# A change to a kernel

A Trainium2 kernel in raw Bass. Each change is traced through the code before it is run; then its result is given, and at the end why.

## The inputs

From the reference program:

~~~python
D_MODEL = 1024
BATCH = 1
SEQ = 256
DEPTH = 2
HEAD_DIM = 64
FOX_HEADS = 4
DIL_HEADS = 4
FOX_W = FOX_HEADS * HEAD_DIM
DIL_W = DIL_HEADS * HEAD_DIM
SSD_HEADS = 8
SSD_HEAD_DIM = 64
SSD_INNER = SSD_HEADS * SSD_HEAD_DIM
SSD_GROUPS = 2
SSD_HPG = SSD_HEADS // SSD_GROUPS
SSD_STATE = 128
SSD_CONV = 4
SSD_CHUNK = 128
SSD_CONV_CH = SSD_INNER + 2 * SSD_GROUPS * SSD_STATE
MIX_WIDTH = FOX_W + DIL_W + SSD_INNER
PROJ_SIZES = (FOX_W, FOX_W, FOX_W, FOX_HEADS, DIL_W, DIL_W, DIL_W, SSD_INNER, SSD_CONV_CH, SSD_HEADS)
IN_PROJ = sum(PROJ_SIZES)
Q_BLOCK = 128
DIL_CONFIGS = ((128, 1), (512, 4), (2048, 16))
ROPE_THETA = 500000.0
ROPE_DIM = HEAD_DIM // 4
MEM_LEN = 256
XA_HEADS = 4
XA_HEAD_DIM = D_MODEL // XA_HEADS
N_GROUPS = 4
EXPERTS_PER_GROUP = 8
N_EXPERTS = N_GROUPS * EXPERTS_PER_GROUP
TOP_K = 2
EXPERT_FF = 512
MOE_BLOCK = 128
EPS = 1e-6
kernel_name = "hybrid_fox_dilated_ssd_hmoe"
~~~

The reference program's inputs, by name, type and shape:

~~~text
x: float32 [1, 256, 1024]
mem: float32 [1, 256, 1024]
norm1_g: float32 [2, 1024]
w_in: float32 [2, 1024, 3084]
fox_fgate_b: float32 [2, 4]
fox_qn_g: float32 [2, 64]
fox_kn_g: float32 [2, 64]
dil_qn_g: float32 [2, 64]
dil_kn_g: float32 [2, 64]
ssd_conv_w: float32 [2, 4, 1024]
ssd_conv_b: float32 [2, 1024]
ssd_dt_bias: float32 [2, 8]
ssd_A_log: float32 [2, 8]
ssd_D: float32 [2, 8]
ssd_norm_g: float32 [2, 512]
w_out: float32 [2, 1024, 1024]
norm2_g: float32 [2, 1024]
mem_norm_g: float32 [2, 1024]
xa_wq: float32 [2, 1024, 1024]
xa_wkv: float32 [2, 1024, 2048]
xa_qn_g: float32 [2, 256]
xa_kn_g: float32 [2, 256]
xa_wo: float32 [2, 1024, 1024]
norm3_g: float32 [2, 1024]
router_wg: float32 [2, 1024, 4]
router_bg: float32 [2, 4]
router_we: float32 [2, 1024, 32]
router_be: float32 [2, 32]
exp_w1: float32 [2, 32, 1024, 512]
exp_w3: float32 [2, 32, 1024, 512]
exp_w2: float32 [2, 32, 512, 1024]
~~~

## The kernel

This version passes the check below. Parts that the changes do not touch are left out, as marked.

~~~python
from collections import namedtuple
from contextlib import ExitStack
import concourse.bass as bass
from concourse import mybir
F32 = mybir.dt.float32
I32 = mybir.dt.int32
ALU = mybir.AluOpType
ACT = mybir.ActivationFunctionType
AX = mybir.AxisListType
P = 128
DEPTH, S, D = 2, 256, 1024
NT = S // P
KC = D // P
# ... lines 14 to 16 left out
NE, FF = 32, 512
QUAD = 4
CAP = P // QUAD
NQ = NE // QUAD
# ... lines 21 to 24 left out
T_FV, T_FF, T_DQK, T_DV, T_Z, T_W = 512, 768, 780, 1292, 1548, 2060
# ... lines 26 to 35 left out
for _n, _w in (("ident", P), ("tri", 3 * P), ("causal", 2 * P), ("dilated", 3 * P), ("cos", NT * 8),
               ("sin", NT * 8), ("pair", 2), ("slots", CAP), ("caps", 8), ("down", NE)):
# ... lines 38 to 40 left out
SLOTS = 6
UNIT = 4096
# ... lines 43 to 47 left out
MOE_UNITS = 12
MOE_TURNS = MOE_UNITS // SLOTS
SPARE_UNITS = (6, 7, 8, 9, 10)
HEAD_ORDER = (6, 7, 8, 0, 1, 2, 3, 9, 4, 5, 10, 11)
RING = []
for _l in range(DEPTH):
    RING += [("dense", _l, _u) for _u in DENSE[_l]]
    RING += [("moe", _l, 0, _n) for _n in range(MOE_UNITS) if _n not in SPARE_UNITS]
    RING += [("moe", _l, _q, _n) for _q in range(1, NQ) for _n in range(MOE_UNITS)]
# ... lines 57 to 66 stand in the diff
IN_FIRST, IN_THEN = ("fv", "fqk"), [("dqk", "z0", "z1", "dv"), ("dqk",)]
XBC_FIRST = [4, 2]
HEADS = [(fam, h) for fam in ("fox", "dil") for h in range(NH)]
BETWEEN = [[[("kv", 0, 0)], [("kv", 0, 1)], [("dT", 0), ("dT", 1), ("kT", 0, 0), ("kv", 1, 0)],
            [("kT", 0, 1), ("kv", 1, 1)], [("kT", 1, 0), ("kv", 2, 0)], [("kT", 1, 1), ("kv", 2, 1)],
# ... lines 72 to 92 left out
def list_jobs(l):
    def two(name, t):
        return [(name, t, 0), (name, t, 1)]
    jobs = [("hT1", t, i) for i in range(2) for t in range(NT)]
    jobs += [("in", n, t) for n in IN_FIRST for t in range(NT)]
# ... lines 98 to 119 left out
NB = 8
B_KV = 2
PINNED = {("hT1", 0, 0): 2, ("hT1", 1, 0): 5, ("hT1", 0, 1): 6, ("hT1", 1, 1): 7, ("rank",): 5, ("total",): 7}
def plan_banks():
    place, uses, n = {}, [0] * NB, 0
    for l in range(DEPTH):
        held = set()
        for job in list_jobs(l):
# ... lines 128 to 154 left out
SCATTER = [(t, c) for c in range(2) for t in range(NT)]
# ... lines 156 to 160 left out
def trunk(nc, a, out):
    with ExitStack() as ctx:
        def sb(name, shape, dt=F32):
            return ctx.enter_context(nc.sbuf_tensor(name, shape, dt))
        per_layer = {}
        def sem(name, n=0):
            s = ctx.enter_context(nc.semaphore(name))
            per_layer[s] = n
            return s
        def at(s, l, n):
            return l * per_layer[s] + n
        ssf = sb("ssf", [P, NT, 16])
        rg = sb("rg", [P, NT, 4, NG])
        ring = sb("ring", [P, SLOTS, UNIT])
        ahead = sb("ahead", [P, UNIT])
        keys_values = sb("keys_values", [P, KC * S + NT * D])
        X = sb("X", [P, NT, D])
# ... lines 178 to 184 left out
        half = sb("half", [P, 16])
# ... lines 186 to 216 left out
        proj, HT = view(proj_ht, 0, NT * T_W), view(proj_ht, NT * T_W, NT, KC, P)
# ... lines 218 to 224 left out
        XS = view(fox_ssd, 2 * NH * S + NT * 2 * NH * (HD + 2), NT, SI)
# ... lines 226 to 273 left out
        SELT = view(proj, 1536, S)
        assert 1792 <= PROJ_HT - UNIT
        HID = view(sq, 0, 4, P)
        HIDT = view(sq, 512, 4, P)
        SIGM = view(Yf, 0, FF)
        k_junk = (ve[0], view(Yf, FF, 512))
        YS = XS[:, :, :].rearrange("p t n -> p (t n)")
# ... lines 281 to 296 left out
        bank = [ctx.enter_context(nc.psum_tensor(f"bank{b}", [P, 512], F32)) for b in range(NB)]
        B_GATH, B_UP, B_HIDT, B_DOWN, B_SCAT = (0, 1), (3, 4), 5, (6, 7), (0, 1, 3, 4)
        B_SELT = B_DOWN[0]
        bank_full = [sem(f"bank_full{b}") for b in range(NB)]
        bank_read = [sem(f"bank_read{b}") for b in range(NB)]
        landed = [sem(f"landed{s}") for s in range(SLOTS)]
# ... lines 303 to 306 left out
        gain_in = sem("gain_in", 16)
# ... lines 308 to 337 left out
        M_ready = sem("M_ready", SH)
        y_head = sem("y_head", SH - 1)
        z_tanh = sem("z_tanh", NT)
        Y_ready = sem("Y_ready", NT)
        xmax = sem("xmax", 2 * XH)
# ... lines 343 to 348 stand in the diff
        half_set = sem("half_set")
        waits_passed = sem("waits_passed")
        def moe_sems(kind):
            return MoeSems(*(sem(kind + name) for name in MoeSems._fields))
        first, extra = moe_sems("first_"), moe_sems("extra_")
        extra_landed = [sem(f"extra_landed{s}") for s in range(SLOTS)]
        def used(s, n, k):
            return s.units_used, n * MOE_UNITS + (MOE_UNITS if s is extra else 0) + k
        def added(s, n, t, c):
# ... lines 358 to 363 stand in the diff
        def free(l, job):
            b, k = PLACE[l, job]
            return bank_read[b], k + 1
        def copied(l, job):
            b, k = PLACE[l, job]
            return bank_read[b], k + 2
        def filled(l, job):
            return bank_full[PLACE[l, job][0]]
# ... lines 372 to 381 left out
        def extra_passes(eng, l, more, quad, before=None, new_pass=None, after=None):
            with eng.If(more > 0):
                done = eng.snap(load_more(eng, 0)) if l else 0
                if before:
                    before()
                with eng.Fori(0, more) as ps:
                    if new_pass:
                        new_pass(ps)
                    with eng.Fori(0, NQ) as q:
                        quad(l, q, (ps + done) * NQ + q, extra)
                if after:
                    after((more + done) * NQ)
        def four(n, base):
            return slice(base, base + n) if isinstance(base, int) else bass.ds(base, n)
        def load_gains(eng, l):
            eng.dma_start(g_ch[:, :, :], a["gains"][l].rearrange("p (i c) -> p i c", c=KC)).then_inc(gain_in, 16)
        def small_loads(eng, l):
            def load(dst, src, done):
                eng.dma_start(dst, src).then_inc(done, 16)
# ... lines 401 to 407 left out
        def _(sp):
# ... lines 409 to 415 left out
            def slot_free(i):
                if i < SLOTS:
                    return
                kind, l, *what = RING[i - SLOTS]
                if kind == "dense":
                    sp.wait_ge(*full(l, last_use(what[0])))
                else:
                    sp.wait_ge(*used(first, l * NQ + what[0], what[1] + 1))
                alone(sp)
            def dense_load(l, unit):
                i = RING_AT["dense", l, unit]
                slot_free(i)
                w, src = dense(l, *unit)
                sp.dma_start(ring_view(i % SLOTS, w), src).then_inc(landed[i % SLOTS], 16)
            def expert_rows(l, q, n):
                name, rows, pair = ("exp_w1", "exp_w3", "exp_w2")[n // 4], n % 4 // 2, n % 2
                w = a[name][l][four(2, q * QUAD + 2 * pair)]
                return w.rearrange("e (p c) n -> p e (c n)", p=P)[:, :, rows * 2048:(rows + 1) * 2048]
            def by_expert(place):
                return place.rearrange("p (e n) -> p e n", e=2)
# ... lines 436 to 441 stand in the diff
                    if l == 0:
                        return
                    sp.wait_ge(*full(1, ("kv", 3, 1)))
                elif i == 1:
                    sp.wait_ge(*full(l, ("kv", 3, 1) if l == 0 else ("ysT", NT - 1)))
                elif i == 2:
                    sp.wait_ge(*full(l, ("ysT", NT - 1)))
                elif i == 3:
                    sp.wait_ge(*full(l, ("xo", XH - 1)))
                else:
                    sp.wait_ge(*full(l, ("router",)))
                alone(sp)
            def head_loads(l):
                for n in HEAD_ORDER:
# ... lines 456 to 460 left out
                    sp.dma_start(by_expert(spare[i]), expert_rows(l, 0, n)).then_inc(spare_in[i], 16)
            def kv_load(i):
                if i:
                    sp.wait_ge(*full(1, ("kv", i - 1, 1)))
                else:
                    sp.wait_ge(*used(first, 0, SPARE_UNITS[0] + 1))
                alone(sp)
                w, src = dense(1, "kv", i)
                sp.dma_start(view(ahead, 0, KC, w), src).then_inc(kv_in, 16)
            def extra_loads(l, q, n, s):
                sp.wait_ge(*used(s, n, 0))
                alone(sp)
                for k in range(MOE_UNITS):
                    slot = (EXTRA_AT[l] + k) % SLOTS
                    if k >= SLOTS:
                        sp.wait_ge(*used(s, n, k - SLOTS + 1))
                        alone(sp)
                    sp.dma_start(by_expert(ring[:, slot, :]), expert_rows(l, q, k)).then_inc(extra_landed[slot], 16)
            for l in range(DEPTH):
                if l == 0:
                    for t in range(NT):
                        sp.dma_start(X[:, t, :], a["x"][0, t * P:(t + 1) * P, :]).then_inc(x_in[t], 16)
                for unit in DENSE[l]:
                    dense_load(l, unit)
                    if l == 0 and unit == ("fqk", 0):
                        sp.dma_start(con[:, P:], a["const"][:, P:]).then_inc(const_in, 16)
                        small_loads(sp, 0)
                        sp.dma_start(mem_raw, a["mem"][0].rearrange("(t p) d -> p t d", p=P)).then_inc(mem_in, 16)
                        load_memT(sp)
                        sp.dma_start(g3[:, :, :], a["gain3"].rearrange("p (l c) -> p l c", c=KC)).then_inc(g3_in, 16)
                head_loads(l)
                for q in range(1, NQ):
# ... lines 493 to 496 left out
                    if q == 1:
                        more = await_more(sp, l)
                    if q == X_AFTER:
                        def ring_used():
                            sp.wait_ge(*used(first, l * NQ + X_AFTER, MOE_UNITS))
                            alone(sp)
                        def all_used(quads):
                            sp.wait_ge(*used(extra, quads, 0))
                            alone(sp)
                        extra_passes(sp, l, more, extra_loads, before=ring_used, after=all_used)
            for t, c in SCATTER:
                sp.wait_ge(*added(first, DEPTH * NQ - 1, t, c))
                alone(sp)
                cols = slice(c * 512, (c + 1) * 512)
                sp.dma_start(out[0, t * P:(t + 1) * P, cols], X[:, t, cols]).then_inc(x_out, 16)
            sp.wait_ge(x_out, 16 * len(SCATTER))
        @block.gpsimd
        def _(pool):
            nc.gpsimd.memset(half[:, :], -0.5).then_inc(half_set, 1)
            pool.wait_ge(half_set, 1)
            steps = [0]
            def rsqrt(ap, n, ready, k, done):
                pool.wait_ge(ready, k)
                alone(pool)
                nc.gpsimd.tensor_scalar(ap, ap, 1.0 / n, EPS, ALU.mult, ALU.add).then_inc(g_step, 1)
                steps[0] += 1
                pool.wait_ge(g_step, steps[0])
                nc.gpsimd.tensor_tensor(ap, ap, half[:, 0:ap.free_size()], ALU.pow).then_inc(done, 1)
# ... lines 525 to 528 left out
            for l in range(DEPTH):
# ... lines 530 to 543 left out
                for i, (n, t) in enumerate(Q_NORMS):
# ... lines 545 to 549 left out
        def _(act):
# ... lines 551 to 553 left out
            nc.scalar.activation(smax[:, 0, :], half[:, 0:NT], ACT.Square)
# ... lines 555 to 565 left out
            def take_kv(l, n, t):
# ... lines 567 to 573 left out
                act.wait_ge(*copied(l, job))
                for h in range(2):
                    part = slice(h * XD, (h + 1) * XD)
# ... lines 577 to 579 left out
            def quad(l, q, n, s):
                act.wait_ge(*used(s, n, 4))
                nc.scalar.activation(SIGM, bank[B_UP[0]][:, :], ACT.Tanh, scale=0.5).then_inc(s.up_tanh, 1)
                act.wait_ge(s.selt_full, n + 1)
                nc.scalar.copy(SELT, bank[B_SELT][:, 0:S]).then_inc(s.SELT_ready, 1)
                keys_values_at = KV_AT.get(q, ()) if s is first and l == 0 else ()
                if keys_values_at:
                    take_kv(1, *keys_values_at[0])
# ... lines 588 to 597 stand in the diff
            for l in range(DEPTH):
                def square_x(k, t):
                    nc.scalar.activation(junk(k, t), X[:, t, :], ACT.Square,
                                         accum_out=ss[:, 2 + t:3 + t]).then_inc(x_ss, 1)
                def rs_known(k, t):
                    act.wait_ge(x_rs, at(x_rs, l, NT * k + t + 1))
                for t in range(NT):
                    if l == 0:
                        act.wait_ge(x_in[t], 16)
                    else:
                        act.wait_ge(*added(first, l * NQ - 1, t, 1))
# ... lines 609 to 615 left out
                def square_heads(n, buf):
                    for t in range(NT):
                        act.wait_ge(*copied(l, ("in", n, t)))
# ... lines 619 to 655 left out
                for k in range(len(HEADS) + 1):
                    if k < KC:
                        if k >= 2:
                            act.wait_ge(conv_gated, at(conv_gated, l, k - 1))
                        else:
                            act.wait_ge(*full(l, ("fT", 1, 1)))
                            act.wait_ge(*copied(l, ("params",)))
                        act.wait_ge(*copied(l, ("xbc", k // 2)))
# ... lines 664 to 684 left out
                for h in range(SH):
# ... lines 686 to 691 left out
                    if h == 2:
# ... lines 693 to 695 left out
                        else:
                            copy_in(n, t)
                            act.wait_ge(*copied(l, (kind, n, t)))
# ... lines 699 to 711 left out
                def take_q(n, t):
                    copy_q(n, t)
                    act.wait_ge(*copied(l, ("q", n, t)))
# ... lines 715 to 747 left out
                for q in range(NQ):
                    if q == 0 and l + 1 < DEPTH:
# ... lines 750 to 752 left out
                    quad(l, q, l * NQ + q, first)
                    if q == 0 and l + 1 < DEPTH:
# ... lines 755 to 757 left out
                    if q == X_AFTER:
                        extra_passes(act, l, more, quad)
        @block.vector
        def _(dve):
# ... lines 762 to 765 left out
            dve.sem_inc(extra.units_used, MOE_UNITS)
# ... lines 767 to 778 left out
            def times_gain(parts, rs, gain):
                for h, part in enumerate(parts):
# ... lines 781 to 787 left out
                times_gain([K_tm[l][:, t, h * XD:(h + 1) * XD] for h in range(2)],
                           ssk[:, t, 2 * n:2 * n + 2], "xa_kn_g").then_inc(k_normed, 1)
            def take_kT(l, n, t):
                copy4(l, ("kT", n, t), KT[:, 4 * n:4 * n + 4, t * P:(t + 1) * P])
            def select(q, places):
# ... lines 793 to 799 stand in the diff
                    ins.then_inc(s.v_moe, 1)
                    dve.wait_ge(s.v_moe, n * V_MOE + n_steps[0])
                my_gates = gates[:, :, four(QUAD, q * QUAD)].unsqueeze(3).to_broadcast([P, NT, QUAD, CAP])
                my_gain = g3[:, l, :]
                select(q, c_("slots") if s is first else slot_no[:, :]).then_inc(s.sel_ready, 1)
                keys_at = K_NORM_AT.get(q, ()) if s is first and l == 0 else ()
                kT_at = KT_AT.get(q, ()) if s is first and l == 0 else ()
                dve.wait_ge(s.sel_ready, n + 1)
                for i in range(4):
                    dve.wait_ge(s.gath_full, n * 4 + i + 1)
                    v.tensor_tensor(XG[:, 2 * i:2 * i + 2, :],
                                    view(bank[B_GATH[i % 2]], i // 2 * 2 * P, 2, P),
                                    bc(my_gain[:, 2 * i:2 * i + 2], 2, P), ALU.mult).then_inc(s.XG_ready, 1)
                if gates_known:
                    gates_known()
                v.tensor_tensor(SELG, SEL, my_gates, ALU.mult).then_inc(s.selg_ready, 1)
                for i, t in keys_at:
                    norm_k(1, i, t)
                dve.wait_ge(s.up_tanh, n + 1)
                step(v.scalar_tensor_tensor(SIGM, SIGM, 1.0, bank[B_UP[0]][:, :], ALU.add, ALU.mult))
                dve.wait_ge(*used(s, n, 8))
                v.scalar_tensor_tensor(HID, SIGM.rearrange("p (q c) -> p c q", c=4), 0.5,
                                       bank[B_UP[1]][:, :].rearrange("p (q c) -> p c q", c=4), ALU.mult, ALU.mult
                                       ).then_inc(s.hid_ready, 1)
# ... lines 824 to 832 stand in the diff
                def transposed_x(name, gain, t):
# ... lines 834 to 843 stand in the diff
                    last = v.tensor_scalar(diag[:, t, :], ident, ss[:, 2 + t:3 + t], None, ALU.mult)
                last.then_inc(diag_ready, 1)
                dve.wait_ge(params_in, at(params_in, l, 16 * N_PARAMS))
                for t in range(NT):
                    dve.wait_ge(*copied(l, ("in", "fv", t)))
                    last = v.tensor_tensor(gate_in[:, t, :], pt[t][:, T_FF:T_FF + 12],
                                           view(row, ROWS["fox_fgate_b"][0], 12), ALU.add)
# ... lines 851 to 856 left out
                link(v.scalar_tensor_tensor(DTs[:, :, :], gate_in[:, :, NH:], 0.0, gate_e[:, :, NH:], ALU.max,
                                            ALU.add))
# ... lines 859 to 866 left out
                def sum_squares(i, buf):
                    for t in range(NT):
                        dve.wait_ge(fd_sq, at(fd_sq, l, NT * i + t + 1))
                        v.tensor_reduce(ssf[:, t, 8 * i:8 * i + 8], view(buf, 512 * t, 8, HD), AX.X, ALU.add
# ... lines 871 to 893 left out
                def take_sums():
# ... lines 895 to 897 left out
                        last = v.tensor_scalar(sums[:, b, :], bk(l, job)[:, 0:S], c_("pair")[:, b:b + 1], None,
                                               ALU.mult)
                    last.then_inc(read(l, job), 1)
                    dve.wait_ge(*copied(l, job))
# ... lines 902 to 911 left out
                def dilated_qk(t):
# ... lines 913 to 925 left out
                    v.tensor_tensor(dq[:, :, 8:16], rope[:, 2], rope[:, 3], ALU.add).then_inc(DQ_ready, 1)
                def mask_scores(k):
                    fam = HEADS[k][0]
                    for t in range(NT):
# ... lines 930 to 941 left out
                        dve.wait_ge(*copied(l, job))
                        v.tensor_scalar(smax[:, k % 2, t:t + 1], smax[:, k % 2, t:t + 1], -1.0, None, ALU.mult
                                        ).then_inc(scores, 1)
                def normalize(p, total, done):
                    link(v.reciprocal(total, total))
                    v.tensor_scalar(p, p, total, None, ALU.mult).then_inc(done, 1)
# ... lines 948 to 1001 left out
                for g in range(2):
                    dve.wait_ge(*copied(l, ("cb", g)))
# ... lines 1004 to 1016 left out
                for t in range(NT):
                    dve.wait_ge(*copied(l, ("xsT", t)))
# ... lines 1019 to 1027 left out
                    v.tensor_tensor_reduce(out=ve[l], in0=Y[:, t, :], in1=Y[:, t, :], scale=1.0, scalar=0.0,
                                           op0=ALU.mult, op1=ALU.add, accum_out=ss[:, 4 + t:5 + t]).then_inc(y_ss, 1)
# ... lines 1030 to 1034 left out
                def residual(name, n, t):
# ... lines 1036 to 1038 left out
                    v.tensor_tensor(x, x, bk(l, job)[:, :], ALU.add).then_inc(read(l, job), 1)
                    if n == 1:
                        dve.wait_ge(*copied(l, (name, 0, t)))
                        dve.wait_ge(*copied(l, (name, 1, t)))
# ... lines 1043 to 1049 left out
                for kind, *what in CROSS_DVE:
# ... lines 1051 to 1064 left out
                    else:
                        k = cross_no(*what)
                        dve.wait_ge(*copied(l, ("xs", *what)))
# ... lines 1068 to 1088 left out
                        last = v.scalar_tensor_tensor(tmp[:, t], src[:, t], top[:, t], c_("down")[:, 0:n],
                                                      ALU.is_equal, ALU.mult)
# ... lines 1091 to 1099 left out
                link(v.tensor_tensor(em[:, :, :].rearrange("p t (g e) -> p t g e", g=NG),
                                     lg[:, :, NG:].rearrange("p t (g e) -> p t g e", g=NG),
                                     rg[:, :, 2, :].unsqueeze(3).to_broadcast([P, NT, NG, EPG]), ALU.add))
                first_max(em[:, :, :], NE, m1, oh[:, 0])
                link(v.scalar_tensor_tensor(em[:, :, :], oh[:, 0], -BIG, em[:, :, :], ALU.mult, ALU.add))
                first_max(em[:, :, :], NE, m2, oh[:, 1])
                v.tensor_tensor(e21, m2, m1, ALU.subtract).then_inc(e_shift, 1)
                v.tensor_tensor(chosen[:, :, :], oh[:, 0], oh[:, 1], ALU.add).then_inc(chosen_ready, 1)
# ... lines 1108 to 1113 left out
                def gates_and_passes():
                    dve.wait_ge(g_exp, at(g_exp, l, 1))
                    link(v.tensor_reduce(g_gate, rg[:, :, 1, :], AX.X, ALU.add))
                    dve.wait_ge(e_exp, at(e_exp, l, 1))
                    link(v.tensor_scalar(p1, e21, 1.0, None, ALU.add))
# ... lines 1119 to 1123 left out
                    link(v.tensor_tensor(gates[:, :, :], gates[:, :, :], em[:, :, :], ALU.add))
                    job = ("total",)
                    dve.wait_ge(*full(l, job))
                    link(v.tensor_reduce(passes[:, 0:1], bk(l, job)[:, 0:NE], AX.X, ALU.max))
# ... lines 1128 to 1130 left out
                    link(v.tensor_reduce(passes[:, 1:2], over[:, 1:8], AX.X, ALU.add))
# ... lines 1132 to 1134 left out
                def next_places(ps):
                    dve.wait_ge(places_set[l], ps + 1)
                    alone(dve)
                    v.tensor_scalar(slot_no[:, :], slot_no[:, :], float(CAP), None, ALU.add).then_inc(places_set[l], 1)
                    dve.wait_ge(places_set[l], ps + 2)
                    alone(dve)
                for q in range(NQ):
                    if l == 0 and q == 1:
# ... lines 1143 to 1149 stand in the diff
                        extra_passes(dve, l, more, quad, before=first_places, new_pass=next_places)
        @block.tensor
        def _(pe):
            def mm(dst, lhsT, rhs, start=True, stop=True):
                return nc.tensor.matmul(dst, lhsT, rhs, start=start, stop=stop)
            def transposes(l, job, srcs, last_wait=lambda eng: None):
                pe.wait_ge(*free(l, job))
                last_wait(pe)
                for i, src in enumerate(srcs):
                    last = nc.tensor.transpose(bk(l, job)[0:src.shape[1], i * P:i * P + src.shape[0]], src,
                                               ident[0:src.shape[0], 0:src.shape[0]])
                last.then_inc(filled(l, job), 1)
            def arrived(l, unit):
# ... lines 1163 to 1177 stand in the diff
                        pe.wait_ge(extra_landed[slot], (n * MOE_TURNS + i // SLOTS + 1) * 16)
                        u = ring[:, slot, :]
                    elif q == 0 and i in SPARE_UNITS:
                        k = SPARE_UNITS.index(i)
                        pe.wait_ge(spare_in[k], at(spare_in[k], l, 16))
                        u = spare[k]
                    else:
                        k = RING_AT["moe", l, q, i]
                        pe.wait_ge(landed[k % SLOTS], (k // SLOTS + 1) * 16)
                        u = ring[:, k % SLOTS, :]
                    return u.rearrange("p (e c n) -> p e c n", e=2, n=width)
                def landed_rows(matrix, rows, width):
                    return [landed_unit(4 * matrix + 2 * rows + pair, width) for pair in range(2)]
                keys_values_at = KV_AT.get(q, ()) if s is first and l == 0 else ()
                def make_kv(i, t):
                    pe.wait_ge(MT_ready, at(MT_ready, 1, 1))
                    pe.wait_ge(kv_in, (i + 1) * 16)
                    tile_job(1, ("kv", i, t), view(ahead, 0, KC, 512), t, MT)
# ... lines 1196 to 1198 left out
                def gather(piece):
                    for c in range(2):
                        col = (piece // 2 * 2 + c) * P
                        for t in range(NT):
                            last = mm(bank[B_GATH[piece % 2]][:, col:col + P], H[:, t, 2 * piece + c, :],
# ... lines 1204 to 1207 left out
                for i in range(8):
# ... lines 1209 to 1212 left out
                    for c in range(2):
                        k = i % 4 * 2 + c
                        for e in range(QUAD):
                            r = slice(CAP * e, CAP * (e + 1))
                            last = mm(bank[B_UP[i // 4]][r, :], XG[:, k, r], u[e // 2][:, e % 2, k % 4, :],
# ... lines 1218 to 1223 left out
                for t in range(NT):
                    last = nc.tensor.transpose(bank[B_SELT][:, t * P:(t + 1) * P], selg[:, t, :], ident)
                last.then_inc(s.selt_full, 1)
                for job in KT_AT.get(q, ()) if keys_values_at else ():
# ... lines 1228 to 1231 left out
                for j in range(4):
                    last = nc.tensor.transpose(bank[B_HIDT][:, j * P:(j + 1) * P], HID[:, j, :], ident)
# ... lines 1234 to 1236 left out
                def down(u, experts, i, c):
                    for e in experts:
                        r = slice(CAP * e, CAP * (e + 1))
                        last = mm(bank[B_DOWN[c]][r, :], HIDT[:, i, r],
                                  u[e // 2][:, e % 2, i % 2, c * 512:(c + 1) * 512], start=i == 0, stop=i == 3)
                    return last
                u = landed_rows(2, 0, 1024)
                for i in range(2):
# ... lines 1245 to 1260 stand in the diff
                        for i in (2, 3):
                            last = down(u, range(QUAD), i, c)
                        if c == 0:
                            last.then_inc(s.down_half, 1)
# ... lines 1265 to 1295 stand in the diff
                transposes(l, ("params",), [p_rows[:, :]], last_wait=alone)
                job = ("rsb",)
                pe.wait_ge(diag_ready, at(diag_ready, l, 1))
                pe.wait_ge(*free(l, job))
                mm(bk(l, job)[:, 0:S], ones, diag.rearrange("p t s -> p (t s)")).then_inc(filled(l, job), 1)
                job = ("cum",)
                pe.wait_ge(DL_ready, at(DL_ready, l, 1))
                pe.wait_ge(*free(l, job))
                mm(bk(l, job)[:, 0:12], tri[:, 0:P], DL[:, 0, :])
                mm(bk(l, job)[:, 12:24], ones, DL[:, 0, :], stop=False)
                mm(bk(l, job)[:, 12:24], tri[:, 0:P], DL[:, 1, :], start=False).then_inc(filled(l, job), 1)
                def channels(i):
                    job = ("xbc", i)
                    w = arrived(l, ("xbc", i // 2))
                    pe.wait_ge(*free(l, job))
                    for j in range(2):
                        c0 = (i % 2 * 2 + j) * P
                        for c in range(KC):
                            last = mm(bk(l, job)[:, j * S:(j + 1) * S], w[:, c, c0:c0 + P], HT[:, :, c, :],
                                      start=c == 0, stop=c == KC - 1)
                    last.then_inc(filled(l, job), 1)
# ... lines 1317 to 1322 left out
                for n in IN_THEN[l]:
                    for t in range(NT):
                        project(n, t)
# ... lines 1326 to 1329 left out
                pe.wait_ge(*free(l, job))
                d = DLx.rearrange("p t g b -> p t (g b)")
                mm(bk(l, job)[:, 0:S], d[:, 0, :], tri[:, 0:S], stop=False)
                mm(bk(l, job)[:, P:S], d[:, 1, :], tri[:, 0:P], start=False).then_inc(filled(l, job), 1)
                def score(job):
                    _, (fam, h), t = job
                    w = (t + 1) * P
                    pe.wait_ge(*free(l, job))
                    if fam == "fox":
                        q, kk = FQT[0:HD + 2, h, t * P:(t + 1) * P], FQT[0:HD + 2, NH + h, 0:w]
                    else:
                        r = slice(HD * (h % 2), HD * (h % 2) + HD)
                        q, kk = DQT[r, h // 2, t * P:(t + 1) * P], DQT[r, 2 + h // 2, 0:w]
                    mm(bk(l, job)[:, 0:w], q, kk).then_inc(filled(l, job), 1)
                def spread(g):
                    job, r = ("L", g), slice(32 * g, 32 * g + 32)
                    pe.wait_ge(*free(l, job))
                    mm(bk(l, job)[:, :], ones[r, :], sums.rearrange("p b s -> p (b s)")[r, :]
                       ).then_inc(filled(l, job), 1)
# ... lines 1349 to 1351 left out
                def attend(k):
                    job = ("o", HEADS[k])
                    pe.wait_ge(*free(l, job))
                    pair = []
                    for k2 in (k - 1, k):
                        fam, h = HEADS[k2]
                        pe.wait_ge(*copied(l, ("pT", HEADS[k2])))
                        if fam == "dil":
                            for t in range(NT):
                                pe.wait_ge(*copied(l, ("in", "dv", t)))
# ... lines 1362 to 1367 left out
                    last.then_inc(filled(l, job), 1)
                for k in range(len(HEADS) + 1):
                    if k == NH:
                        for t in range(NT):
                            pe.wait_ge(*copied(l, ("dT", t)))
# ... lines 1373 to 1401 left out
                for g in range(2):
                    job, Bg, Cg = ("cb", g), xc[:, 4 + g, :], xc[:, 6 + g, :]
                    pe.wait_ge(*free(l, job))
                    mm(bk(l, job)[:, 0:S], Bg[:, 0:P], Cg)
                    mm(bk(l, job)[:, S:3 * P], Bg[:, P:S], Cg[:, P:S]).then_inc(filled(l, job), 1)
# ... lines 1407 to 1412 left out
                def out1(n, t, chunks):
                    job, w = ("out1", n, t), arrived(l, ("w_out", n))
                    if chunks[0] == 0:
                        pe.wait_ge(*free(l, job))
                    for c in chunks:
                        last = mm(bk(l, job)[:, :], mixT[:, t, c, :], w[:, c, :], start=c == 0, stop=c == KC - 1)
                    if chunks[-1] == KC - 1:
                        last.then_inc(filled(l, job), 1)
                for k in (1, 3, 5, 7):
                    pe.wait_ge(*copied(l, ("o", HEADS[k])))
                for n in range(2):
                    out1(n, 0, range(4))
                for t in range(NT):
                    pe.wait_ge(*copied(l, ("xsT", t)))
                    pe.wait_ge(*free(l, ("y", t)))
                for h in range(SH):
# ... lines 1429 to 1432 left out
                    if h == SH - 1:
                        y0.then_inc(filled(l, ("y", 0)), 1)
                    mm(bk(l, ("y", 1))[:, c], M[:, P:S], XS[:, 0, c], stop=False)
                    y1 = mm(bk(l, ("y", 1))[:, c], M[:, S:], XS[:, 1, c], start=False)
                    y1.then_inc(filled(l, ("y", 1)) if h == SH - 1 else y_head, 1)
# ... lines 1438 to 1442 left out
                pe.wait_ge(*copied(l, ("ysT", 0)))
                for n in range(2):
                    out1(n, 0, range(4, KC))
                pe.wait_ge(*copied(l, ("ysT", 1)))
# ... lines 1447 to 1468 left out
                def out2(n, t, chunks=range(KC)):
                    job, w = ("out2", n, t), arrived(l, ("wo", n))
                    if chunks[0] == 0:
                        pe.wait_ge(*free(l, job))
                    for c in chunks:
                        if c % 2 == 0:
                            pe.wait_ge(*copied(l, ("xo", c // 2)))
                        last = mm(bk(l, job)[:, :], mixT[:, t, c, :], w[:, c, :], start=c == 0, stop=c == KC - 1)
                    if chunks[-1] == KC - 1:
                        last.then_inc(filled(l, job), 1)
                for job in CROSS_PE:
# ... lines 1480 to 1483 left out
                    elif job[0] == "xs":
                        _, t, h = job
                        pe.wait_ge(*copied(l, ("qT", t, h // 2)))
                        pe.wait_ge(*free(l, job))
# ... lines 1488 to 1490 left out
                        last.then_inc(filled(l, job), 1)
# ... lines 1492 to 1495 left out
                    elif job[0] == "out2":
                        out2(0, 0, range(4))
                    else:
                        h = job[1]
                        for t in range(NT):
                            pe.wait_ge(*copied(l, ("xpT", t, h)))
                        pe.wait_ge(*free(l, job))
                        for i in range(2):
                            d0 = h * XD + i * P
                            for m in range(2):
                                last = mm(bk(l, job)[:, i * S:(i + 1) * S], VM[:, m, d0:d0 + P],
                                          XPT[h % 2][:, m, :, :].rearrange("p t s -> p (t s)"),
                                          start=m == 0, stop=m == 1)
                        last.then_inc(filled(l, job), 1)
# ... lines 1510 to 1514 left out
                def logits(t):
                    both_copied("xT", t)
                    w = NG + NE
                    for c in range(KC):
                        last = mm(bk(l, ("router",))[:, t * w:(t + 1) * w], HT[:, t, c, :], wr[:, c, :],
# ... lines 1520 to 1525 left out
                pe.wait_ge(*free(l, ("router",)))
# ... lines 1527 to 1529 left out
                logits(1).then_inc(filled(l, ("router",)), 1)
                job = ("rank",)
                pe.wait_ge(*free(l, job))
                for _ in range(N_IDLE):
                    mm(bk(l, job)[:, 0:S], ident, tri[:, 0:S])
                pe.wait_ge(chosen_ready, at(chosen_ready, l, 1))
                mm(bk(l, job)[:, 0:NT * NE], tri[:, 0:P], chosen_flat, stop=False)
                mm(bk(l, job)[:, NE:NT * NE], ones, chosen[:, 0, :], start=False).then_inc(filled(l, job), 1)
                job = ("total",)
                pe.wait_ge(*free(l, job))
                for t in range(NT):
                    last = mm(bk(l, job)[:, 0:NE], ones, chosen[:, t, :], start=t == 0, stop=t == NT - 1)
                last.then_inc(filled(l, job), 1)
# ... lines 1543 to 1549 stand in the diff
                        extra_passes(pe, l, more, quad)
def constants():
    import numpy as np
    p = np.arange(P)[:, None]
    j = np.arange(P)[None, :]
# ... lines 1555 to 1563 left out
    for t in range(NT):
        d = (t * P + p) - np.arange((t + 1) * P)[None, :]
        m = sum(((d >= 0) & (d <= w) & (d % r == 0)).astype(np.float64) for w, r in ((128, 1), (512, 4), (2048, 16)))
        dil.append(np.where(m > 0, HD ** 0.5 * np.log(np.maximum(m, 1)), -BIG))
# ... lines 1568 to 1572 left out
    put("pair", p % 32 == np.arange(2)[None, :])
    put("slots", np.arange(CAP)[None, :])
    put("caps", (np.arange(8) * CAP)[None, :])
    put("down", (NE - np.arange(NE))[None, :])
    return con
WEIGHTS = ["x", "mem", "w_in", "w_out", "xa_wq", "xa_wkv", "xa_wo", "exp_w1", "exp_w3", "exp_w2"]
def lay_out(inputs):
# ... lines 1580 to 1583 left out
    arrays["chan"] = np.concatenate([g["ssd_conv_w"].reshape(DEPTH, -1, P), g["ssd_conv_b"].reshape(DEPTH, -1, P),
                                     g["ssd_norm_g"].reshape(DEPTH, -1, P)], axis=1)
    gains = np.stack([g["norm1_g"], g["mem_norm_g"], g["norm2_g"]], axis=1).reshape(DEPTH, 3, KC, P)
    arrays["gains"] = np.ascontiguousarray(gains.transpose(0, 3, 1, 2)).reshape(DEPTH, P, 3 * KC)
    w_fv = np.concatenate([g["w_in"][:, :, C_FV:C_DQK], g["w_in"][:, :, C_DT:C_DT + SH]], axis=2)
    arrays["w_fv"] = np.ascontiguousarray(w_fv.reshape(DEPTH, KC, P, -1).transpose(0, 2, 1, 3)).reshape(DEPTH, P, -1)
    arrays["gain3"] = np.ascontiguousarray(g["norm3_g"].reshape(DEPTH, P, KC).transpose(1, 0, 2)).reshape(P, -1)
    arrays["router"] = np.concatenate([g["router_wg"], g["router_we"]], axis=2).reshape(DEPTH, P, -1)
# ... lines 1592 to 1605 left out
~~~

## The check

Each version is built for the chip and then run in the instruction-level simulator with its race detector on. The run must end, and the outputs must be finite and agree with the reference within bounds. A version can fail by a data race, a semaphore race, a deadlock, NaN or inf, wrong values, a read of memory that it has not written, or a refusal by the build. The simulator fills memory that was never written with NaN and refuses most reads of bytes that still belong to an earlier tile.

## Change 1, to the kernel above

~~~diff
--- before.py
+++ after.py
@@ -57,10 +57,10 @@
 RING_AT = {_e: _i for _i, _e in enumerate(RING)}
 X_AFTER = 3
 EXTRA_AT = [RING_AT[("moe", _l, X_AFTER, MOE_UNITS - 1)] + 1 for _l in range(DEPTH)]
-KV_AT = {1: [(0, 0), (0, 1)], 2: [(1, 0)], 3: [(1, 1)], 4: [(2, 0)], 5: [(2, 1)], 6: [(3, 0)], 7: [(3, 1)]}
-KV_UNIT_AT = {1: 0, 2: 1, 4: 2, 6: 3}
-K_NORM_AT = {2: [(0, 0), (0, 1)], 3: [(1, 0)], 4: [(1, 1)]}
-KT_AT = {2: [(0, 0), (0, 1)], 4: [(1, 0), (1, 1)]}
+KV_AT = {1: [(0, 0), (0, 1)], 2: [(1, 0), (1, 1)], 3: [(2, 0)], 4: [(2, 1)], 5: [(3, 0)], 6: [(3, 1)]}
+KV_UNIT_AT = {1: 0, 2: 1, 3: 2, 5: 3}
+K_NORM_AT = {2: [(0, 0), (0, 1)], 3: [(1, 0), (1, 1)]}
+KT_AT = {2: [(0, 0), (0, 1)], 3: [(1, 0), (1, 1)]}
 IN_COLS = {"fqk": (C_FQK, 512, 0), "fv": (C_FV, 268, T_FV), "dqk": (C_DQK, 512, T_DQK), "dv": (C_DV, 256, T_DV),
            "z0": (C_Z, 256, T_Z), "z1": (C_Z + 256, 256, T_Z + 256)}
 PROJ_HT = NT * T_W + NT * KC * P
@@ -343,6 +343,7 @@
         xprobs = sem("xprobs", 2 * XH)
         g_shift, g_exp = sem("g_shift", 1), sem("g_exp", 1)
         e_shift, e_exp = sem("e_shift", 1), sem("e_exp", 1)
+        row_in = [sem(f"row_in{c}", 16) for c in range(2)]
         chosen_ready = sem("chosen_ready", 1)
         places_set = [sem(f"places_set{l}") for l in range(DEPTH)]
         x_out = sem("x_out")
@@ -358,6 +359,8 @@
             return s.x_added, n * len(SCATTER) + SCATTER.index((t, c)) + 1
         def bk(l, job):
             return bank[PLACE[l, job][0]]
+        def scatter_bank(s, q, i):
+            return B_SCAT[i % 2 if s is first and q == NQ - 1 else i]
         def full(l, job):
             b, k = PLACE[l, job]
             return bank_full[b], k + 1
@@ -436,6 +439,13 @@
             def ring_load(l, q, n):
                 i = RING_AT["moe", l, q, n]
                 slot_free(i)
+                if q == NQ - 1 and n >= MOE_UNITS - 2:
+                    c = n - (MOE_UNITS - 2)
+                    w = a["exp_w2"][l][four(QUAD, q * QUAD)].rearrange("e (p c) n -> p e c n", p=P)
+                    place = ring[:, i % SLOTS, :].rearrange("p (c e n) -> p c e n", c=2, n=512)
+                    for k, done in enumerate((row_in[c], landed[i % SLOTS])):
+                        sp.dma_start(place[:, k], w[:, :, 2 + k, c * 512:(c + 1) * 512]).then_inc(done, 16)
+                    return
                 sp.dma_start(by_expert(ring[:, i % SLOTS, :]), expert_rows(l, q, n)).then_inc(landed[i % SLOTS], 16)
             def spare_free(l, i):
                 if i == 0:
@@ -588,10 +598,12 @@
                 act.wait_ge(s.hidt_full, n + 1)
                 nc.scalar.copy(HIDT, bank[B_HIDT][:, :].rearrange("p (c s) -> p c s", c=4)).then_inc(s.HIDT_ready, 1)
                 for c in range(2):
-                    if c == 0:
+                    if c == 1:
+                        act.wait_ge(*used(s, n, MOE_UNITS))
+                    elif s is first and q == NQ - 1:
+                        act.wait_ge(*used(s, n, MOE_UNITS - 1))
+                    else:
                         act.wait_ge(s.down_half, n + 1)
-                    else:
-                        act.wait_ge(*used(s, n, MOE_UNITS))
                     nc.scalar.copy(YS[:, c * 512:(c + 1) * 512], bank[B_DOWN[c]][:, :]).then_inc(s.YS_ready, 1)
                 for job in keys_values_at[1:]:
                     take_kv(1, *job)
@@ -793,7 +805,7 @@
                 mine = rank[:, :, four(QUAD, q * QUAD)].unsqueeze(3).to_broadcast([P, NT, QUAD, CAP])
                 places = places.unsqueeze(1).unsqueeze(1).to_broadcast([P, NT, QUAD, CAP])
                 return v.tensor_tensor(SEL, mine, places, ALU.is_equal)
-            def quad(l, q, n, s, gates_known=None):
+            def quad(l, q, n, s, gates_known=None, between=None):
                 n_steps = [0]
                 def step(ins):
                     n_steps[0] += 1
@@ -824,9 +836,11 @@
                 for i, t in kT_at:
                     take_kT(1, i, t)
                 for i, (t, c) in enumerate(SCATTER):
+                    if i == 2 and between:
+                        between()
                     dve.wait_ge(s.scat_full, n * 4 + i + 1)
                     x = X[:, t, c * 512:(c + 1) * 512]
-                    v.tensor_tensor(x, x, bank[B_SCAT[i]][:, :], ALU.add).then_inc(s.x_added, 1)
+                    v.tensor_tensor(x, x, bank[scatter_bank(s, q, i)][:, :], ALU.add).then_inc(s.x_added, 1)
                 dve.wait_ge(s.x_added, n * 4 + 4)
                 assert n_steps[0] == V_MOE
             for l in range(DEPTH):
@@ -834,10 +848,16 @@
                     for i in range(2):
                         gained(l, (name, t, i), gain[:, 4 * i:4 * i + 4], HT[:, t, 4 * i:4 * i + 4, :])
                 v.memset(xin[:, :, 0:3], 0.0)
-                dve.wait_ge(gain_in, at(gain_in, l, 16))
-                for i in range(2):
+                def first_transposed(l, i):
                     for t in range(NT):
                         gained(l, ("hT1", t, i), g_ch[:, G_X, 4 * i:4 * i + 4], HT[:, t, 4 * i:4 * i + 4, :])
+                def next_transposed():
+                    dve.wait_ge(gain_in, at(gain_in, l + 1, 16))
+                    first_transposed(l + 1, 0)
+                if l == 0:
+                    dve.wait_ge(gain_in, at(gain_in, l, 16))
+                    first_transposed(l, 0)
+                first_transposed(l, 1)
                 dve.wait_ge(ident_in, 16)
                 for t in range(NT):
                     dve.wait_ge(x_rs, at(x_rs, l, t + 1))
@@ -1143,7 +1163,8 @@
                         dve.wait_ge(gain_in, at(gain_in, 1, 16))
                         gain_memT(1)
                         dve.wait_ge(params_in, at(params_in, 1, 16 * N_PARAMS))
-                    quad(l, q, l * NQ + q, first, gates_known=gates_and_passes if q == 0 else None)
+                    quad(l, q, l * NQ + q, first, gates_known=gates_and_passes if q == 0 else None,
+                         between=next_transposed if q == NQ - 1 and l + 1 < DEPTH else None)
                     if q == 1:
                         more = await_more(dve, l)
                     if q == X_AFTER:
@@ -1163,15 +1184,17 @@
                 i = RING_AT["dense", l, unit]
                 pe.wait_ge(landed[i % SLOTS], (i // SLOTS + 1) * 16)
                 return ring_view(i % SLOTS, IN_COLS.get(unit[0], (0, 512))[1])
-            def tile_job(l, job, w, t, lhs):
-                pe.wait_ge(*free(l, job))
-                for c in range(KC):
+            def tile_job(l, job, w, t, lhs, chunks=range(KC)):
+                if chunks[0] == 0:
+                    pe.wait_ge(*free(l, job))
+                for c in chunks:
                     last = mm(bk(l, job)[:, 0:w.shape[2]], lhs[:, t, c, :], w[:, c, :], start=c == 0, stop=c == KC - 1)
-                last.then_inc(filled(l, job), 1)
+                if chunks[-1] == KC - 1:
+                    last.then_inc(filled(l, job), 1)
             def transpose_keys(l, n, t):
                 pe.wait_ge(k_normed, at(k_normed, l, NT * n + t + 1))
                 transposes(l, ("kT", n, t), [K_tm[l][:, t, j * P:(j + 1) * P] for j in range(4)])
-            def quad(l, q, n, s):
+            def quad(l, q, n, s, between=None):
                 def landed_unit(i, width):
                     if s is extra:
                         slot = (EXTRA_AT[l] + i) % SLOTS
@@ -1245,16 +1268,34 @@
                     for c in range(2):
                         last = down(u, range(QUAD), i, c)
                 last.then_inc(s.units_used, 2)
+                def scatter(c):
+                    for i, (t, half) in enumerate(SCATTER):
+                        if half == c:
+                            pe.wait_ge(s.YS_ready, n * 2 + c + 1)
+                            mm(bank[scatter_bank(s, q, i)][:, :], SELT[:, t * P:(t + 1) * P],
+                               YS[:, c * 512:(c + 1) * 512]).then_inc(s.scat_full, 1)
                 if s is first and q == NQ - 1:
-                    u = []
-                    for pair in range(2):
-                        u.append(landed_unit(10 + pair, 1024))
-                        for c in range(2):
-                            for i in (2, 3):
-                                last = down(u, (2 * pair, 2 * pair + 1), i, c)
-                            if pair == 1 and c == 0:
-                                last.then_inc(s.down_half, 1)
+                    for c in range(2):
+                        for i in (2, 3):
+                            if i == 2:
+                                pe.wait_ge(row_in[c], at(row_in[c], l, 16))
+                            else:
+                                landed_unit(10 + c, 512)
+                            u = ring[:, RING_AT["moe", l, q, 10 + c] % SLOTS, :].rearrange("p (c e n) -> p c e n", c=2, n=512)
+                            for e in range(QUAD):
+                                r = slice(CAP * e, CAP * (e + 1))
+                                last = mm(bank[B_DOWN[c]][r, :], HIDT[:, i, r], u[:, i - 2, e, :],
+                                          start=False, stop=i == 3)
+                                if c == 1 and i == 2 and e == 0:
+                                    last.then_inc(s.down_half, 1)
                         last.then_inc(s.units_used, 1)
+                        if c == 0:
+                            scatter(0)
+                        else:
+                            if between:
+                                between()
+                            pe.wait_ge(s.x_added, n * 4 + 2)
+                            scatter(1)
                 else:
                     u = landed_rows(2, 1, 1024)
                     for c in range(2):
@@ -1265,31 +1306,40 @@
                     last.then_inc(s.units_used, 2)
                 for job in keys_values_at[1:]:
                     make_kv(*job)
-                for i, (t, c) in enumerate(SCATTER):
-                    pe.wait_ge(s.YS_ready, n * 2 + c + 1)
-                    mm(bank[B_SCAT[i]][:, :], SELT[:, t * P:(t + 1) * P], YS[:, c * 512:(c + 1) * 512]
-                       ).then_inc(s.scat_full, 1)
+                if not (s is first and q == NQ - 1):
+                    for c in range(2):
+                        scatter(c)
             pe.wait_ge(ident_in, 16)
             for l in range(DEPTH):
                 def both_copied(name, t):
                     for i in range(2):
                         pe.wait_ge(*copied(l, (name, t, i)))
+                def chunk_columns(i):
+                    return [slice((4 * i + j) * P, (4 * i + j + 1) * P) for j in range(4)]
                 def transpose_x(name, t, i):
-                    chunks = [slice((4 * i + j) * P, (4 * i + j + 1) * P) for j in range(4)]
-                    transposes(l, (name, t, i), [X[:, t, c] for c in chunks])
-                for i in range(2):
+                    transposes(l, (name, t, i), [X[:, t, c] for c in chunk_columns(i)])
+                def next_transposes():
                     for t in range(NT):
-                        if l == 0:
+                        pe.wait_ge(*added(first, l * NQ + NQ - 1, t, 0))
+                        transposes(l + 1, ("hT1", t, 0), [X[:, t, c] for c in chunk_columns(0)])
+                def project(n, t, chunks=range(KC)):
+                    tile_job(l, ("in", n, t), arrived(l, (n, 0)), t, HT, chunks)
+                if l == 0:
+                    for i in range(2):
+                        for t in range(NT):
                             pe.wait_ge(x_in[t], 16)
-                        else:
-                            pe.wait_ge(*added(first, l * NQ - 1, t, i))
-                        transpose_x("hT1", t, i)
-                def project(n, t):
-                    tile_job(l, ("in", n, t), arrived(l, (n, 0)), t, HT)
+                            transpose_x("hT1", t, i)
+                else:
+                    for t in range(NT):
+                        pe.wait_ge(*copied(l, ("hT1", t, 0)))
+                        project(IN_FIRST[0], t, range(4))
+                    for t in range(NT):
+                        pe.wait_ge(*added(first, l * NQ - 1, t, 1))
+                        transpose_x("hT1", t, 1)
                 for n in IN_FIRST:
                     for t in range(NT):
                         both_copied("hT1", t)
-                        project(n, t)
+                        project(n, t, range(4, KC) if l and n == IN_FIRST[0] else range(KC))
                 if l == 0:
                     pe.wait_ge(const_in, 16)
                 pe.wait_ge(params_in, at(params_in, l, 16 * N_PARAMS))
@@ -1543,7 +1593,8 @@
                 pe.wait_ge(H_ready, at(H_ready, l, NT))
                 alone(pe)
                 for q in range(NQ):
-                    quad(l, q, l * NQ + q, first)
+                    quad(l, q, l * NQ + q, first,
+                         between=next_transposes if q == NQ - 1 and l + 1 < DEPTH else None)
                     if q == 1:
                         more = await_more(pe, l)
                     if q == X_AFTER:
~~~

### Trace

1. Hunks in order.
 - `KV_AT`, `KV_UNIT_AT`, `K_NORM_AT`, `KT_AT`: layer 1's key/value work moves earlier in layer 0's quads; q 7 has none.
 - `row_in`: two new semaphores, 16 per layer.
 - `scatter_bank`: the last first-pass quad scatters through banks 0,1,0,1.
 - `ring_load`: units 10 and 11 of q 7 become column halves, two DMAs each.
 - ACT `quad`: the wait before the c=0 copy of YS.
 - DVE `quad`: `between` before scatter i=2; scatter bank.
 - DVE layer head: `hT1` half 0 of layer 1 is consumed in layer 0's q 7.
 - `tile_job`: a `chunks` argument.
 - PE `quad`: down products by column, `scatter(c)`, `between`.
 - PE layer head: `next_transposes`, and `fv` projected in two parts.

2. Schedule of kv. At q 1, kv(0,0) and kv(0,1); q 2, kT(0,0) and kT(0,1), then kv(1,0), with kv(1,1) at the tail through `keys_values_at[1:]`; q 3, kT(1,0), kT(1,1), kv(2,0); q 6, kv(3,1). Does each use have its producer? K norms at q 2 use q 1's results; at q 3 they use (1,0) and (1,1), both taken by ACT in q 2. `kv_load(2)` waits for `full(1, ("kv", 1, 1))`, issued in q 2; `kv_load(3)` waits for kv(2,1), issued in q 4. All producers are earlier.

3. Does bank numbering agree with the q 2 order? PE issues kT(0,0), kT(0,1), kv(1,0), kv(1,1). A quad with two kv jobs and kT jobs together is new. `free` waits for `bank_read[b] >= k + 1`, with k from the order in the job list. If the list puts kv(1,1) before the kT jobs in one bank, PE would wait for a job it issues later. The lines that list these jobs (98 to 119) are left out, so this remains open.

4. DMA shapes. `exp_w2` for four experts becomes [128,4,4,1024]; `w[:, :, 2 + k, c*512:(c+1)*512]` is [128,4,512]. `place` splits 4096 as c=2, e=4, n=512, so `place[:, k]` is [128,4,512]. The old units 10 and 11 carried row chunks 2 and 3 (`n % 4 // 2` is 1); the new ones carry the same chunks by column. PE reads `u[:, i - 2, e, :]`, so i=2 takes k=0 and i=3 takes k=1. Values agree.

5. Semaphores of those units. `landed` still receives 16 once per ring entry, so `(k // SLOTS + 1) * 16` holds. `row_in[c]` gets 16 per layer, waited at 16 and 32. Each DMA is waited on its own full count, as the Trainium skill's page on DMA requires of in-flight transfers. i=2 waits for `row_in[c]`; i=3 calls `landed_unit(10 + c, 512)`, where 4096 splits as 2*4*512. Both writes follow one `slot_free`. Both halves are covered.

6. Slot release. `units_used` reaches 10 after the first down half, 11 after all c=0 matmuls and 12 after c=1. Unit 10 holds only c=0 columns and unit 11 only c=1, so releases at 11 and 12 are right. `down_half` rises once per quad still, so later waits at n+1 have their count.

7. The q 7 handshake on PE and ACT. ACT waits `used(s, n, MOE_UNITS - 1)`, count 11, copies bank 6 to YS, and raises `YS_ready` to 2n+1. PE `scatter(0)` waits for that and writes banks 0 and 1. PE then writes bank 7, reaching 12, and ACT copies c=1. Bank 6 is read while bank 7 is written: different banks. The accumulation chains in 6 and 7 began with start at i=0 and continue with `start=False`; scatters touch other banks, so no written-bits are cleared.

8. Reuse of banks 0 and 1 for i=2 and 3. PE waits `s.x_added` at n*4+2 before `scatter(1)`, which DVE reaches only after reading both banks. Order of `scat_full` is i=0,1,2,3, as DVE counts it. No conflict there.

9. Can `between` deadlock? PE waits `added(first, 7, t, 0)`, counts 29 and 30 for n=7; DVE supplies both before its own `between()`. PE transposes into pinned banks 2 and 5. Bank 5 was B_HIDT, read by ACT before `HIDT_ready`, which the down products need. Bank 2's kv work ended in q 6. DVE then copies into HT and goes on to i=2, whose scatter PE issues after its transposes. `gain_in` at 32 was already met in q 1. The chain closes.

10. X and HT. PE reads X columns 0:512 while DVE later adds 512:1024: disjoint. HT occupies words 4120 to 6168 of `proj_ht`; SELT ends at 1792, so HT does not overwrite SELT. The assertion leaves a tail unit at 2072 to 6168, seemingly a spare for q 0 only, long read by q 7. The remaining views are left out.

11. Split `fv` in layer 1. `tile_job` takes `free` when `chunks[0] == 0` and increments when the last chunk is 7: one wait and one increment per job. Chunks 0..3 need HT half 0, guarded by `copied(l, ("hT1", t, 0))`; 4..7 need half 1, guarded by `both_copied`. kv jobs use the default and are unchanged. DVE runs `first_transposed(1, 0)` only in `between`, then `first_transposed(l, 1)`: no double consumption.

12. Which banks hold early `fv`? These matmuls may run while DVE still reads banks 0 and 1 for i=2 and 3, since the wait is only on half 0. The PSUM page makes two engines on one bank an error. Placement in 6 or 7 would also make `free` wait for `hT1` half 1, issued later on PE. In 3 or 4 both are avoided, and moving the last scatters off 3 and 4 frees exactly those. The placing lines (128 to 154) are left out. Bank 3 and 4 readers, tanh, the SIGM step and HID, finish before the down products.

13. SELT and YS lifetime. `fv` results reach `proj` only after the `fv` group, and the TensorE page states that matmuls complete in program order, so `scatter(1)` has read SELT and YS first. Layer 1's last quad has `between=None`, and final stores wait on the same counts.

14. Extra passes. Every special branch tests `s is first` before q, so a register q never reaches a Python comparison, and the extra quads keep four scatter banks.

15. Weighing. No printed line gives a fault. The riskiest access is the early `fv` matmul against DVE's scatter reads; `scatter_bank` confines these to 0 and 1, and the bank choice of `fv` is unseen. The order of kv(1,1) against the kT jobs in the list comes next. The forecast is a pass, with a hang or bank conflict as the alternatives.

Verdict before the run: it passes the check (chance of passing: 70 in 100).

### Result

The version passed the check. It also gave the right result on a Trainium2 chip.

## Why change 1 passed

A near version failed with a semaphore race:

~~~text
SemaphoreRace: PE (I-6368) waits for semaphore $187 row_in >= 16, which can be met by SP (I-502) (incremented it to 16) and also by SP (I-506) (incremented it to 32): on hardware the wait may pass after either.
~~~

From that version to this one:

~~~diff
--- before.py
+++ after.py
@@ -344,5 +344,5 @@
         g_shift, g_exp = sem("g_shift", 1), sem("g_exp", 1)
         e_shift, e_exp = sem("e_shift", 1), sem("e_exp", 1)
-        row_in = sem("row_in", 32)
+        row_in = [sem(f"row_in{c}", 16) for c in range(2)]
         chosen_ready = sem("chosen_ready", 1)
         places_set = [sem(f"places_set{l}") for l in range(DEPTH)]
@@ -444,5 +444,5 @@
                     w = a["exp_w2"][l][four(QUAD, q * QUAD)].rearrange("e (p c) n -> p e c n", p=P)
                     place = ring[:, i % SLOTS, :].rearrange("p (c e n) -> p c e n", c=2, n=512)
-                    for k, done in enumerate((row_in, landed[i % SLOTS])):
+                    for k, done in enumerate((row_in[c], landed[i % SLOTS])):
                         sp.dma_start(place[:, k], w[:, :, 2 + k, c * 512:(c + 1) * 512]).then_inc(done, 16)
                     return
@@ -1279,5 +1279,5 @@
                         for i in (2, 3):
                             if i == 2:
-                                pe.wait_ge(row_in, at(row_in, l, 16 * (c + 1)))
+                                pe.wait_ge(row_in[c], at(row_in[c], l, 16))
                             else:
                                 landed_unit(10 + c, 512)
~~~

The easiest place to break is the new split load of units 10 and 11 in quad 7. Each unit has two DMAs; the first of each signals `row_in`, and PE starts the i=2 products once that count is met.

The near version had one `row_in = sem("row_in", 32)` and waited `16 * (c + 1)`. The message says PE's wait for 16 can be met by SP I-502 (to 16) and also by I-506 (to 32); likely these are the unit 10 and unit 11 loads of layer 0. Nothing orders the second after PE's wait or after the first load's increments: `slot_free` for unit 11 waits only for the unit six ring entries earlier, unit 5, which PE releases before the down products. The DMA page gives the hardware reason: a DMA's 16 increments come from engines that finish independently, so one DMA's early increments can fill another's count.

The fix is `row_in = [sem(f"row_in{c}", 16) for c in range(2)]`, with `row_in[c]` in both the load and the wait. The remaining sharing, layer 0 against layer 1, is ordered: the layer 1 load's `slot_free` waits for `used(first, ...)` in layer 1's quad 7, which PE reaches after the layer 0 wait. The `landed` semaphores are separate per slot.

The trace in hindsight. The forecast was right. Step 5 decided it: each DMA has its own full count, and `row_in[c]` gives the targets 16 and 32. It did not say what orders layer 1's load after layer 0's wait; `slot_free` does. Step 14 says "Every special branch tests `s is first` before q"; `ring_load` tests `if q == NQ - 1 and n >= MOE_UNITS - 2` with no `s`. Its conclusion about the extra quads stands, since `extra_loads` does not use it. Step 7 says "Bank 6 is read while bank 7 is written", which is not so in quad 7: before the c=1 products, `scatter(0)` makes PE wait for `YS_ready` at 2n+1, which ACT raises when its copy of bank 6 is done. Its conclusion of no conflict stands. Steps 3, 10 and 12 rested on left-out lines: the job list, the views and the bank placing. For the tested inputs, the result settles the doubts about kv(1,1) against the kT jobs and about the bank of the early `fv` product.

To carry over. When one load is split into DMAs with separate waits, check that no two that can be in flight together share a semaphore on which a partial count is waited, and find the wait that orders each reuse.
